# A change to a kernel

A Trainium2 kernel in Tile. Each change is traced through the code before it is run; then its result is given, and at the end why.

## The inputs

From the reference program:

~~~python
D_MODEL = 1024
BATCH = 1
SEQ = 256
DEPTH = 1
N_META = 16
DN_HEADS = 4
DN_HEAD_DIM = 128
DN_WIDTH = DN_HEADS * DN_HEAD_DIM
DN_CONV = 4
DN_CHUNK = 64
SB_HEADS = 8
SB_HEAD_DIM = 64
SB_WIDTH = SB_HEADS * SB_HEAD_DIM
SB_BLOCK = 128
N_BRANCH = 2
IN_COLS = 4 * DN_WIDTH + 2 * DN_HEADS + 3 * SB_WIDTH + N_BRANCH * D_MODEL
SPLIT_POINTS = [3 * DN_WIDTH, 4 * DN_WIDTH, 4 * DN_WIDTH + DN_HEADS, 4 * DN_WIDTH + 2 * DN_HEADS,
                4 * DN_WIDTH + 2 * DN_HEADS + 3 * SB_WIDTH]
COL_DN_V0 = 2 * DN_WIDTH
COL_SB_V0 = 4 * DN_WIDTH + 2 * DN_HEADS + 2 * SB_WIDTH
N_GROUPS = 4
EXPERTS_PER_GROUP = 8
TOP_K_IN_GROUP = 2
EXPERT_FF = 256
DEEPNORM_ALPHA = (2.0 * DEPTH) ** 0.25
DEEPNORM_BETA = (8.0 * DEPTH) ** -0.25
LN_EPS = 1e-5
RMS_EPS = 1e-6
kernel_name = "hybrid_gdn_stickbreak_hiermoe_block"
~~~

The reference program's inputs, by name, type and shape:

~~~text
x: float32 [1, 256, 1024]
meta_tokens: float32 [16, 1024]
ln_emb_g: float32 [1024]
ln_emb_b: float32 [1024]
w_in: float32 [1, 1024, 5640]
b_gate: float32 [1, 2, 1024]
dn_conv_w: float32 [1, 4, 1536]
dn_a_log: float32 [1, 4]
dn_dt_bias: float32 [1, 4]
dn_norm_g: float32 [1, 128]
w_branch_dn: float32 [1, 512, 1024]
w_branch_sb: float32 [1, 512, 1024]
w_out: float32 [1, 1024, 1024]
ln1_g: float32 [1, 1024]
ln1_b: float32 [1, 1024]
router_group_w: float32 [1, 1024, 4]
router_group_b: float32 [1, 4]
router_expert_w: float32 [1, 4, 1024, 8]
router_expert_b: float32 [1, 4, 8]
expert_w_gate: float32 [1, 4, 8, 1024, 256]
expert_w_up: float32 [1, 4, 8, 1024, 256]
expert_w_down: float32 [1, 4, 8, 256, 1024]
ln2_g: float32 [1, 1024]
ln2_b: float32 [1, 1024]
~~~

## The kernel

This version passes the check below. Parts that the changes do not touch are left out, as marked.

~~~python
from contextlib import ExitStack
import concourse.bass as bass
import concourse.tile as tile
from concourse import mybir
from concourse._compat import with_exitstack
F32 = mybir.dt.float32
F32R = mybir.dt.float32r
BF16 = mybir.dt.bfloat16
I32 = mybir.dt.int32
U32 = mybir.dt.uint32
AF = mybir.ActivationFunctionType
ALU = mybir.AluOpType
AX = mybir.AxisListType
PSUM = bass.MemoryType.PSUM
P = 128
D = 1024
KT = 8
NM = 16
NT = 256
L = NM + NT
HD = 4
HS = 8
NG = 4
EG = 8
NE = NG * EG
FF = 256
CAP = 64
QC = 32
NSLOT = 2 * NT
GU_EX, DN_EX = 4, 3
GU_EE, GU_MP = 2, 1
# ... lines 32 to 43 stand in the diff
NEG = -1.0e30
def f32(ap):
    return ap.bitcast(F32)
def bc(ap, shape):
    return ap.broadcast_to(shape)
def weave(fill, *chains):
    done = [0.0] * len(chains)
    live = [True] * len(chains)
    for _ in fill:
        for i, (g, n) in enumerate(chains):
            done[i] += n
            while live[i] and done[i] >= 1.0:
                done[i] -= 1.0
                live[i] = next(g, "end") != "end"
def drain(g):
    for _ in g:
        pass
@with_exitstack
def block_kernel(ctx: ExitStack, tc: tile.TileContext, io, out, dbg=None):
    nc = tc.nc
    V, A, G, T, S = nc.vector, nc.scalar, nc.gpsimd, nc.tensor, nc.sync
    ctx.enter_context(tc.manual_schedule(engines={mybir.EngineType.Pool}))
    A.preload_act_table_set("silu_and_others")
    const = ctx.enter_context(tc.tile_pool(name="const", bufs=1))
    psp_cm = tc.tile_pool(name="psp", bufs=1, space=PSUM)
    psp = psp_cm.__enter__()
    PB = {"acc": 2, "gd": 3, "sb": 3}
    def ps(tag, name):
        return psp.tile([P, 512], F32, tag=tag, bufs=PB[tag], name=name)
    def v4(t):
        return t.rearrange("p (h t) -> p h t", h=HD)
    late_cm = tc.tile_pool(name="late", bufs=1)
    lt = ctx.enter_context(late_cm)
    rg = ctx.enter_context(tc.tile_pool(name="rg", bufs=1, reuse_waits="tile"))
    br_cm = tc.tile_pool(name="br", bufs=1)
    br = br_cm.__enter__()
    ht_cm = tc.tile_pool(name="ht", bufs=1)
    ht = ht_cm.__enter__()
    pools = {"hx": ctx.enter_context(tc.tile_pool(name="hx", bufs=1, side="right", reuse_waits="tile"))}
    glp = ctx.enter_context(tc.tile_pool(name="glp", bufs=1, side="right", reuse_waits="tile"))
    x0_cm = tc.tile_pool(name="x0", bufs=1)
    x0 = x0_cm.__enter__()
    hx = pools["hx"].tile([P, 2048], F32, name="h1", tag="rd", bufs=1).rearrange("p (t d) -> p t d", t=2)
    xt = [hx[:, t, :] for t in range(2)]
    xm = x0.tile([NM, D], F32, name="xm")
    rows = x0.tile([P, P], F32, name="rows")
    S.dma_start(xm, io["meta_tokens"])
    S.dma_start(xt[0], io["x"][:P, :])
    A.dma_start(rows[0:8, :], io["ln_emb_g"].rearrange("(r p) -> r p", p=P))
    S.dma_start(xt[1], io["x"][P:, :])
    A.dma_start(rows[8:16, :], io["ln_emb_b"].rearrange("(r p) -> r p", p=P))
    A.dma_start(rows[16:64, :], io["dn_conv_w"].rearrange("j (r p) -> (j r) p", p=P))
    A.dma_start(rows[64:80, :], io["b_gate"].rearrange("j (r p) -> (j r) p", p=P))
    A.dma_start(rows[80:81, :], io["dn_norm_g"].rearrange("(r p) -> r p", p=P))
    NROW = 81
    RB = const.tile([56, 256], F32R, name="RB")
    lnr = ht.tile([56, 256], F32, name="lnr")
    lnh = ht.tile([56, 256], F32R, name="lnh")
    sel = const.tile([56, 24], F32R, name="sel")
    self_ = ht.tile([56, 24], F32, name="self_")
    asc = ht.tile([56, 1], F32, name="asc")
    wba = ht.tile([P, KT, 8], F32, name="wba")
    alog = ht.tile([P, HD], F32, name="alog")
    dtb = ht.tile([P, HD], F32, name="dtb")
    ident = const.tile([P, P], F32, name="ident")
    G.memset(ident, 0.0)
    G.affine_select(ident, ident, pattern=[[-1, P]], compare_op=ALU.not_equal, fill=1.0, base=0, channel_multiplier=1)
# ... lines 111 to 118 left out
    G.affine_select(le, le, pattern=[[1, P]], compare_op=ALU.is_ge, fill=0.0, base=0, channel_multiplier=-1)
    gt = ht.tile([P, P], F32, name="gt")
    G.memset(gt, 1.0)
    G.affine_select(gt, gt, pattern=[[-1, P]], compare_op=ALU.is_gt, fill=0.0, base=0, channel_multiplier=1)
    ones = ht.tile([P, P], F32, name="ones")
    G.memset(ones, 1.0)
    def same(t, b, n):
        t = t.rearrange("p (r j) -> p r j", j=b)
        G.affine_select(t, t, pattern=[[-b, n // b], [0, b]], compare_op=ALU.is_ge, fill=0.0, base=0, channel_multiplier=1)
        G.affine_select(t, t, pattern=[[b, n // b], [0, b]], compare_op=ALU.is_ge, fill=0.0, base=b - 1, channel_multiplier=-1)
# ... lines 129 to 139 left out
    def row_stats(st, n, name):
# ... lines 141 to 143 left out
        G.tensor_scalar(r[:n], mv[:n, 1:2], LN_EPS, None, op0=ALU.add)
# ... lines 145 to 157 left out
    T.transpose(ptr[:, :NROW], rows[:NROW, :], ident[:NROW, :NROW])
# ... lines 159 to 167 left out
    for k in range(KT):
        pt = ps("gd" if k % 2 else "sb", f"pt{k}")
        for xa, n, c0 in ((xt[0], P, NM), (xm, NM, 0), (xt[1], P, NM + P)):
            T.transpose(pt[:, c0:c0 + n], xa[:n, k * P:(k + 1) * P], ident[:n, :n])
# ... lines 172 to 175 left out
        else:
            V.tensor_scalar(hf, pt[:, :L], gcol(k), bcol(k), op0=ALU.mult, op1=ALU.add)
# ... lines 178 to 183 left out
    def load_split(src, name, pool=None, bufs=WB, sub=None):
# ... lines 185 to 189 left out
        S.dma_start(raw, src)
# ... lines 191 to 194 left out
        T.matmul(pt, lh, rh, start=first, stop=False)
        T.matmul(pt, lh, rl, start=False, stop=False)
        T.matmul(pt, ll, rh, start=False, stop=last)
    w_in = io["w_in"].rearrange("(k p) c -> p k c", p=P)
    todo, split = [], []
    def columns(c0, n, n0, use):
        todo.extend((c0 + j * P, n0, use, j) for j in range(n // P))
# ... lines 202 to 219 left out
    idb = const.tile([P, P], BF16, name="idb")
# ... lines 221 to 225 left out
    def masks():
        G.memset(hsel, 1.0)
        G.affine_select(hsel, hsel, pattern=[[-16, HD]], compare_op=ALU.is_ge, fill=0.0, base=0, channel_multiplier=1)
        G.affine_select(hsel, hsel, pattern=[[16, HD]], compare_op=ALU.is_ge, fill=0.0, base=15, channel_multiplier=-1)
        yield
        G.tensor_sub(lt_, le, ident)
        G.tensor_copy(ltb, lt_)
        G.tensor_sub(ltm, lem, ident[:64, :64])
        yield
        G.tensor_copy(idb, ident)
        G.tensor_scalar(negu, gt, NEG, None, op0=ALU.mult)
# ... lines 237 to 239 left out
        for b, m in off.items():
            v, o = (t.rearrange("p (r c j) -> p r c j", c=2, j=b // 2) for t in (m, ones))
            G.affine_select(v, o, pattern=[[b, P // b], [256, 2], [0, b // 2]], compare_op=ALU.is_ge, fill=0.0, base=b // 2 - 1 - 256, channel_multiplier=-1)
            if b < P:
                G.affine_select(v, v, pattern=[[-b, P // b], [0, 2], [0, b // 2]], compare_op=ALU.is_ge, fill=0.0, base=0, channel_multiplier=1)
# ... lines 245 to 247 left out
        G.affine_select(n2, n2, pattern=[[-1, P]], compare_op=ALU.not_equal, fill=1.0, base=0, channel_multiplier=1)
# ... lines 249 to 253 left out
    def conv_use(r):
        def use(pt, j):
            y = qkv[:, r + j, :]
            A.activation(y, pt[:, :L], AF.Identity, scale=ccol(3, r + j))
            for s in (1, 2, 3):
                V.scalar_tensor_tensor(y[:, s:], pt[:, :L - s], ccol(3 - s, r + j), y[:, s:], op0=ALU.mult, op1=ALU.add)
            A.activation(y, y, AF.Silu)
        return use
    zT = mx.tile([P, 4, NT], F32, name="zT")
# ... lines 263 to 265 left out
    odT = [br.tile([P, HD, NT], F32R, name=f"od{n}") for n in "hl"]
    sqT = mx.tile([P, 4, NT], F32, name="sqT")
# ... lines 268 to 272 left out
    osT = [br.tile([P, 4, NT], F32R, name=f"os{n}") for n in "hl"]
# ... lines 274 to 281 left out
    def sv_use(pt, j):
# ... lines 283 to 285 left out
        for i, (n, c0) in enumerate(((P, NM), (P, NM + P), (NM, 0))):
            T.transpose(pt2[:n, i * P:(i + 1) * P], t[:, c0:c0 + n], ident)
        cs = slice(j * P, (j + 1) * P)
        for i in range(2):
            A.copy(sv[i][:, cs], pt2[:, i * P:(i + 1) * P])
            A.copy(svm[i][32 * i:32 * i + NM, cs], pt2[:NM, 2 * P:3 * P])
    gate = br.tile([P, 16, NT], F32, name="gate")
# ... lines 293 to 314 left out
    baT = mx.tile([8, 64 + NT], F32, name="baT")
    A.copy(baT[:, 64:], pba[:8, NM:L])
    A.copy(baT[:, :64].rearrange("p (h t) -> p h t", h=HD), bc(pba[:8, None, :NM], [8, HD, NM]))
    pbt = ps("gd", "pbt")
    for c in range(2):
        T.transpose(pbt[:, c * 8:c * 8 + 8], baT[:, 64 + c * P:64 + (c + 1) * P], ident[:8, :8])
    T.transpose(pbt[:64, 16:24], baT[:, :64], ident[:8, :8])
# ... lines 322 to 327 left out
    V.tensor_add(aa[:, :8].rearrange("p (c h) -> p c h", c=2), pb2[:, :, 4:], bc(dtb[:, None, :], [P, 2, HD]))
# ... lines 329 to 331 left out
    V.tensor_mul(jm, jm, bc(hsel[:, None, :], [64, 2, HD]))
    V.tensor_reduce(bb[:64, 8:9], jm[:, 0, :], axis=AX.X, op=ALU.add)
    V.tensor_reduce(aa[:64, 8:9], jm[:, 1, :], axis=AX.X, op=ALU.add)
# ... lines 335 to 342 left out
    def gating():
# ... lines 344 to 346 left out
        V.tensor_copy(xin[:, 2, :8].rearrange("p (c h) -> p c h", c=2), bc(alog[:, None, :], [P, 2, HD]))
# ... lines 348 to 350 left out
        V.tensor_reduce(xin[:64, 2, 8:9], je, axis=AX.X, op=ALU.add)
# ... lines 352 to 363 left out
        for d in (15, 13, 11, 9, 7, 5, 3):
            V.scalar_tensor_tensor(poly, poly, 1.0 / d, z2, op0=ALU.add, op1=ALU.mult)
        V.scalar_tensor_tensor(poly, poly, 1.0, zz, op0=ALU.add, op1=ALU.mult)
        V.tensor_scalar_mul(poly, poly, 2.0)
        V.scalar_tensor_tensor(poly, aa, 0.0, poly, op0=ALU.max, op1=ALU.add)
# ... lines 369 to 377 left out
    def invert(n, nh, mtf, name, box):
        bufs = 1 if n == 64 else 2
        def pst(nm):
            return ps("gd", f"{nm}{name}")[:n, :nh * n].rearrange("p (h t) -> p h t", h=nh)
        def level(b):
            mb = mx.tile([n, nh, n], F32R, name=f"mb{b}{name}", tag=f"mb{n}", bufs=2 * bufs)
            G.tensor_tensor(mb, mtf, bc(off[b][:n, None, :n], [n, nh, n]), op=ALU.mult)
# ... lines 385 to 387 left out
        V.tensor_mul(pT, mtf, bc(n2[:n, None, :n], [n, nh, n]))
        p0 = pst("i0")
        for h in range(nh):
            T.transpose(p0[:, h, :], f32(pT[:, h, :]), ident[:n, :n])
# ... lines 392 to 417 left out
        V.tensor_sub(xo, bc(ident[:n, None, :n], [n, nh, n]), pe_)
# ... lines 419 to 428 left out
    def meta(box):
# ... lines 430 to 433 left out
        T.transpose(pk[:64, :P], kTm, ident)
# ... lines 435 to 446 left out
        V.tensor_scalar(coef4, hsel, coefm, None, op0=ALU.mult)
# ... lines 448 to 461 left out
        V.tensor_add(mtfm[:, 0, :], mtfm[:, 0, :], ident[:64, :64])
# ... lines 463 to 469 left out
        T.transpose(pv[:64, P:2 * P], vTm, ident)
# ... lines 471 to 481 left out
    def local(c, box):
        tok = slice(NM + c * P, NM + (c + 1) * P)
        Aall = mx.tile([P, HD, P], F32, name=f"Aall{c}", tag="gtmp", bufs=2)
        gc = gg[:, 4 * c:4 * c + 4]
        V.tensor_mul(Aall, bc(gt[:, None, :], [P, HD, P]), bc(gc[:, :, None], [P, HD, P]))
        pD = v4(ps("gd", f"pD{c}"))
        for h in range(HD):
            T.matmul(pD[:, h, :], Aall[:, h, :], le, start=True, stop=False)
            T.matmul(pD[:, h, :], idb, negu, start=False, stop=True)
# ... lines 491 to 493 left out
        V.tensor_mul(Es, E, bc(lt_[:, None, :], [P, HD, P]))
        yield
        pk = v4(ps("gd", f"pk{c}"))
        for h in range(HD):
            T.transpose(pk[:, h, :], kT(h)[:, tok], ident)
# ... lines 499 to 502 left out
        if c == 0:
            kd = mx.tile([P, HD, P], F32, name=f"kd{c}")
            V.tensor_mul(kd, pk, bc(esuf(c)[:, :, None], [P, HD, P]))
# ... lines 506 to 518 left out
        V.tensor_add(mtf, mtf, bc(ident[:, None, :], [P, HD, P]))
# ... lines 520 to 525 left out
        for h in range(HD):
            T.transpose(pq[:, h, :], qT(h)[:, tok], ident)
# ... lines 528 to 530 left out
        V.tensor_scalar(rq, rq, RMS_EPS, float(P), op0=ALU.add, op1=ALU.mult)
        G.tensor_tensor(rq, rq, mhalf, op=ALU.pow)
        yield
        pv = v4(ps("gd", f"pv{c}"))
        for h in range(HD):
            T.transpose(pv[:, h, :], vT(h)[:, tok], ident)
        vsc = mx.tile([P, HD, P], F32, name=f"vsc{c}", tag="vsc", bufs=2)
        V.tensor_mul(vsc, pv, bc(vs[:, :, None], [P, HD, P]))
# ... lines 539 to 544 left out
    def scan_state(c, st, box):
        kd, rq, s, tT, vsc, QL = box[0]
        St = st[-1]
        tok = slice(NM + c * P, NM + (c + 1) * P)
# ... lines 549 to 551 left out
        for h in range(HD):
            V.scalar_tensor_tensor(vsc[:, h, :], pkS[:, h, :], nedec[:, 4 * c + h:4 * c + h + 1], vsc[:, h, :], op0=ALU.mult, op1=ALU.add)
# ... lines 554 to 558 left out
        V.tensor_mul(vt, pvp, bc(s[:, :, None], [P, HD, P]))
# ... lines 560 to 566 left out
        if c == 0:
# ... lines 568 to 571 left out
            for h in range(HD):
                V.scalar_tensor_tensor(Sn[:, h, :], St[:, h, :], etot(c)[:, h:h + 1], pS[:, h, :], op0=ALU.mult, op1=ALU.add)
# ... lines 574 to 584 left out
        V.tensor_scalar(sso, sso, 1.0 / P, RMS_EPS, op0=ALU.mult, op1=ALU.add)
        G.tensor_tensor(sso, sso, mhalf, op=ALU.pow)
# ... lines 587 to 591 left out
        for h in range(HD):
            T.transpose(poT[:, h, :], o[:, h, :], ident)
        of = mx.tile([P, HD, P], F32, name=f"of{c}", tag="gtmp", bufs=2)
# ... lines 595 to 597 left out
        if dbg and "odT" in dbg:
            S.dma_start(dbg["odT"][:, :, c * P:(c + 1) * P], of)
        yield
    def both(a, b):
        live = [a, b]
# ... lines 603 to 615 left out
    def stick_breaking():
        for j in range(4):
            po = ps("sb", f"po{j}")
            for e in range(2):
                h = 2 * j + e
                r = slice(64 * e, 64 * e + 64)
                pz = ps("sb", f"pz{h}")
                for c, (c0, n) in enumerate(((0, N0), (N0, N1))):
                    T.matmul(pz[:, c0:c0 + n], sqT[r, j, c * P:(c + 1) * P], skT[r, j, :n], start=True, stop=False)
                    T.matmul(pz[:, c0 + n - P:c0 + n], idb, negm, start=False, stop=True)
# ... lines 626 to 629 left out
                for c0, n in ((0, N0), (N0, N1)):
                    k_ = kp[:, c0:c0 + n][:, ::-1]
                    V.tensor_tensor_scan(k_, k_, bc(one1, [P, n]), 1.0, op0=ALU.mult, op1=ALU.mult)
                    V.tensor_mul(sg[:, c0 + NM:c0 + n - 1], sg[:, c0 + NM:c0 + n - 1], kp[:, c0 + NM + 1:c0 + n])
# ... lines 634 to 638 left out
                for i, c0 in enumerate((NM, N0 + NM, N0 + NM + P)):
                    T.transpose(pw[:, i * P:(i + 1) * P], sg[:, c0:c0 + P], ident)
                T.transpose(pw[:64, 3 * P:4 * P], wm, ident)
# ... lines 642 to 645 left out
                hc = slice(64 * h, 64 * h + 64)
                T.matmul(po[r, :P], sv[0][:, hc], wT[:, 0, :], start=True, stop=False)
                T.matmul(po[r, :P], svm[0][:, hc], wTm, start=False, stop=True)
                T.matmul(po[r, P:NT], sv[0][:, hc], wT[:, 1, :], start=True, stop=False)
                T.matmul(po[r, P:NT], sv[1][:, hc], wT[:, 2, :], start=False, stop=False)
                T.matmul(po[r, P:NT], svm[1][:, hc], wTm, start=False, stop=True)
                yield
            osf = mx.tile([P, NT], F32, name=f"osf{j}", tag="osf", bufs=2)
            A.copy(osf, po[:, :NT])
            A.copy(osT[0][:, j, :], osf)
            V.tensor_sub(osT[1][:, j, :], osf, f32(osT[0][:, j, :]))
            if dbg and "osT" in dbg:
                S.dma_start(dbg["osT"][:, j, :], osf)
    def parameter_rows():
# ... lines 660 to 665 left out
        for i in (0, 32):
            G.affine_select(self_, self_, pattern=[[-1, 24]], compare_op=ALU.not_equal, fill=1.0, base=-i, channel_multiplier=1)
        for i, v in ((40, ALPHA), (32, 1.0), (8, ALPHA)):
            G.affine_select(asc, asc, pattern=[[0, 1]], compare_op=ALU.is_ge, fill=v, base=-i, channel_multiplier=1)
        for i, nm in enumerate(("ln1_g", "ln1_b", "ln2_g", "ln2_b", "ln_emb_g", "ln_emb_b")):
            for r in (0, 32):
                S.dma_start(lnr[r + 4 * i:r + 4 * i + 4, :], io[nm].rearrange("(n c) -> n c", n=4))
        V.tensor_scalar(lnr, lnr, asc, None, op0=ALU.mult)
# ... lines 674 to 677 left out
    def row(pt, i, n, start, stop):
        for q in range(2):
            c = 4 * i + 2 * n + q
            T.matmul(pt[:, q * NT:(q + 1) * NT], bc(sel[:, c:c + 1], [56, P]), RB, start=start, stop=stop)
# ... lines 682 to 689 left out
    S.dma_start(wr[:, :, :NG], io["router_group_w"].rearrange("(k p) c -> p k c", p=P))
    for g in range(NG):
        S.dma_start(wr[:, :, NG + g * EG:NG + (g + 1) * EG], io["router_expert_w"][g].rearrange("(k p) e -> p k e", p=P))
# ... lines 693 to 709 left out
    def load_gu(*es):
        for e in es:
            if e < NE:
                raw[e] = [unit("gu", f"gu{e}").rearrange("p (a k f) -> p a k f", a=2, k=KT), None]
                for a_, nm in enumerate(("expert_w_gate", "expert_w_up")):
                    S.dma_start(raw[e][0][:, a_], io[nm][e].rearrange("(p k) f -> p k f", k=KT))
    def load_dn(*es):
        for e in es:
            if e < NE:
                raw[e][1] = unit("rd", f"dn{e}").rearrange("p (r d) -> p r d", r=2)
                S.dma_start(raw[e][1], io["expert_w_down"][e].rearrange("(p r) d -> p r d", r=2))
# ... lines 721 to 723 left out
    mgT = [tl.tile([P, KT, NT], F32R, name=f"mg{n}") for n in "hl"]
# ... lines 725 to 737 left out
    S.dma_start(ln1r[:KT, :], io["ln1_g"].rearrange("(r p) -> r p", p=P))
    S.dma_start(ln1r[KT:, :], io["ln1_b"].rearrange("(r p) -> r p", p=P))
# ... lines 740 to 744 left out
    def router():
        S.dma_start(bias[:, :NG], io["router_group_b"].partition_broadcast(P))
        S.dma_start(bias[:, NG:], io["router_expert_b"].partition_broadcast(P))
        S.dma_start(g1, io["ln1_g"].rearrange("(p k) -> p k", k=KT))
        S.dma_start(b1, io["ln1_b"].rearrange("(p k) -> p k", k=KT))
        plc = ps("gd", "plc")
        T.transpose(plc[:, :2 * KT], ln1r, ident[:2 * KT, :2 * KT])
        ln1c = tl.tile([P, 2 * KT], F32, name="ln1c")
        A.copy(ln1c, plc[:, :2 * KT])
        for i, (o, c) in enumerate(((wrb, KT), (wr, 0))):
            G.tensor_tensor(o, wr, bc(ln1c[:, c:c + KT][:, :, None], [P, KT, NG + NE]), op=ALU.mult)
            V.tensor_reduce(wrk[:, i, :], o.rearrange("p k c -> p c k"), axis=AX.X, op=ALU.add)
        pws = ps("gd", "pws")[:, :2 * (NG + NE)].rearrange("p (i c) -> p i c", i=2)
        T.matmul(pws, bc(one1, [P, P]), wrk, start=True, stop=True)
        V.tensor_add(bias, bias, pws[:, 0, :])
        V.tensor_copy(wsum, pws[:, 1, :])
    def residual(n):
        for i, op in ((4, ALU.mult), (5, ALU.add)):
# ... lines 763 to 769 left out
    for f in range(0, KT, 2):
        ws = [(weights(f), odT), (weights(f + 1), osT)]
        for j in range(2):
            cs = slice(j * P, (j + 1) * P)
            pts = []
            for b, ((wh, wl), o_) in enumerate(ws):
                pt = ps("acc" if b else "sb", f"pbr{f + j}_{b}")
                for k in range(4):
                    mm3(pt[:, :NT], wh[:, k, cs], wl[:, k, cs], o_[0][:, k, :], o_[1][:, k, :], k == 0, k == 3)
                pts.append(pt)
            t0 = tl.tile([P, NT], F32, name=f"m0{f + j}", tag="m0", bufs=2)
            t1 = tl.tile([P, NT], F32, name=f"m1{f + j}", tag="m1", bufs=2)
            V.tensor_mul(t0, pts[0][:, :NT], gate[:, f + j, :])
            V.tensor_mul(t1, pts[1][:, :NT], gate[:, 8 + f + j, :])
            (G if f + j in POOL_ADD else V).tensor_tensor(t0, t0, t1, op=ALU.add)
# ... lines 785 to 791 left out
    xn_cm = tc.tile_pool(name="xn", bufs=1, reuse_waits="tile")
    xn = ctx.enter_context(xn_cm)
# ... lines 794 to 800 left out
    spill = nc.dram_tensor("spill", (NT, D), F32).ap()
    def logits_half(t, n):
        pt = ps("sb", f"h1T{t}{n}")
        for k in range(4):
            T.transpose(pt[:, k * P:(k + 1) * P], h1[t][:, (4 * n + k) * P:(4 * n + k + 1) * P], ident)
# ... lines 806 to 810 left out
    def logits(t, pool):
# ... lines 812 to 815 left out
        V.tensor_scalar(nmr, nmu, r, None, op0=ALU.mult)
        V.scalar_tensor_tensor(lg[:, t], wsum, nmu, plgs[t], op0=ALU.mult, op1=ALU.add)
        V.scalar_tensor_tensor(lg[:, t], lg[:, t], r, bias, op0=ALU.mult, op1=ALU.add)
        route(t)
        A.activation(h1[t], h1[t], AF.Identity, bias=nmr, scale=r)
        for l_, n in ((xnh, "h"), (xnl, "l")):
            l_.append(pool.tile([P, 1024], F32R, name=f"xn{n}{t}", tag=f"xn{t}{n}").rearrange("p (k q) -> p k q", k=KT))
        A.dma_start(spill[t * P:(t + 1) * P, :], h1[t])
        A.copy(xnh[t], hv[t])
        if t == 0:
            low(G, 0, slice(0, 4))
# ... lines 827 to 829 left out
    G.iota(desc, [[-1, EG]], base=EG, channel_multiplier=0, allow_small_or_imprecise_dtypes=True)
# ... lines 831 to 834 left out
    def gap(t):
# ... lines 836 to 838 left out
        V.tensor_reduce(dm[:, t, :], m0, axis=AX.X, op=ALU.add)
    def route(t):
# ... lines 841 to 844 left out
        d3 = bc(desc[:, None, :], [P, NG, EG])
        x3 = lambda m: bc(m[:, :, None], [P, NG, EG])
        V.tensor_reduce(gm[:, t, :], gl, axis=AX.X, op=ALU.max)
        a, b, og = s_("ga", NG), s_("gb", 1), s_("go", NG)
        V.scalar_tensor_tensor(a, gl, gm[:, t, :], desc[:, :NG], op0=ALU.is_equal, op1=ALU.mult)
        V.tensor_reduce(b, a, axis=AX.X, op=ALU.max)
        V.tensor_scalar(og, a, b, None, op0=ALU.is_equal)
        x, ms = el, []
        for i in range(2):
            m, a, b, o = s_(f"m{i}", NG), s_("a"), s_("b", NG), s_("o")
            V.tensor_reduce(m, x, axis=AX.X, op=ALU.max)
            V.tensor_tensor(v3(a), x, x3(m), op=ALU.is_equal)
            V.tensor_tensor(v3(a), v3(a), d3, op=ALU.mult)
            V.tensor_reduce(b, v3(a), axis=AX.X, op=ALU.max)
            V.tensor_tensor(v3(o), v3(a), x3(b), op=ALU.is_equal)
            V.tensor_tensor(v3(AA[:, i, t, :]), v3(o), x3(og), op=ALU.mult)
            ms.append(m)
            if i == 0:
                x = v3(s_("x"))
                V.scalar_tensor_tensor(x, v3(o), NEG, el, op0=ALU.mult, op1=ALU.add)
# ... lines 865 to 869 left out
    for n in range(2):
        pts = [ps("acc", f"pw{n}_{t}") for t in range(2)]
        ns = slice(n * 512, (n + 1) * 512)
        if n:
            ws = [weights(12)] + [load_split(*stream[13 + i], wo, 3, G if 13 + i in POOL_SUB else V) for i in range(3)]
            load_gu(0, 1, 2, 3)
            load_dn(0, 1, 2)
        steps = [(t, i) for t in range(2) for i in range(4)] if n else [(t, i) for i in range(4) for t in range(2)]
        for t, i in steps:
            wh, wl = ws[i] if n else weights(8 + i)
            ts_ = slice(t * P, (t + 1) * P)
            for k in range(2):
                kk = 2 * i + k
                mm3(pts[t], mgT[0][:, kk, ts_], mgT[1][:, kk, ts_], wh[:, k, :], wl[:, k, :], kk == 0, kk == KT - 1)
            if i == 3:
                V.scalar_tensor_tensor(h1[t][:, ns], h1[t][:, ns], ALPHA, pts[t], op0=ALU.mult, op1=ALU.add)
                V.bn_stats(st1[t][:, n, :], h1[t][:, ns])
                if n == 0:
                    logits_half(t, 0)
                elif t == 0:
                    logits(t, xn)
    wo_cm.__exit__(None, None, None)
    mo = ctx.enter_context(tc.tile_pool(name="mo", bufs=1, reuse_waits="tile"))
    rtm = f32(lt.tile([P, 1024], F32R, name="rtm", tag="wr0"))
    rtn = [0]
    def rt(name, *dims, n=P, dt=F32, at=None):
        size = 1
        for d in dims:
            size *= d
        words = (size + 1) // 2 if dt == BF16 else size
        if at is None:
            at = rtn[0]
            rtn[0] += words
        r = rtm[:n, at:at + words]
        if dt != F32:
            r = r.bitcast(dt)
        if len(dims) == 3:
            r = r.rearrange("p (a b c) -> p a b c", a=dims[0], b=dims[1])
        elif len(dims) == 2:
            r = r.rearrange("p (a b) -> p a b", a=dims[0])
        return r
    ms = tc.manual_schedule(engines={mybir.EngineType.PE, mybir.EngineType.Activation, mybir.EngineType.DVE})
    ms.__enter__()
    logits(1, xn)
    oneb = rt("oneb", P, dt=BF16)
    G.memset(oneb, 1.0)
    offs = rt("offs", 1 + NE)
    G.memset(offs[:, 0:1], 1.0)
    iot = rt("iot", NSLOT)
    G.iota(iot, [[1, NSLOT]], base=1, channel_multiplier=0, allow_small_or_imprecise_dtypes=True)
    tl_cm.__exit__(None, None, None)
    psp_cm.__exit__(None, None, None)
    pools["ee"] = ctx.enter_context(tc.tile_pool(name="ee", bufs=1, side="right", reuse_waits="tile"))
    load_dn(3)
    load_gu(4, 5)
    load_dn(4, 5)
    pools["mp"] = ctx.enter_context(tc.tile_pool(name="mp", bufs=1, reuse_waits="tile"))
    load_gu(6)
    psm = ctx.enter_context(tc.tile_pool(name="psm", bufs=1, space=PSUM, reuse_waits="tile"))
    def pm(tag, name):
        return psm.tile([P, 512], F32, tag=tag, bufs=2 if tag == "g" else 1, name=name)
    gl = lg[:, :, :NG]
    def warm_up(src, n, name):
        pwm = pm("g", name)
        for _ in range(n):
            T.matmul(pwm[:src.shape[1], :P], src, ident, start=True, stop=True)
    def r2(name, n=1):
        return rt(name, 2, n)
    pr = pm("y", "pr")
    T.matmul(pr[:, :NE], ltb, asb[:, 0, :], start=True, stop=True)
    T.matmul(pr[:, NE:2 * NE], oneb, asb[:, 0, :], start=True, stop=False)
    warm_up(lg.rearrange("p t c -> p (t c)"), NW1, "pwm1")
# ... lines 942 to 947 stand in the diff
    V.tensor_copy(rkc[:, :2, :].rearrange("p a e -> p (a e)"), pr[:, :2 * NE])
# ... lines 949 to 955 stand in the diff
    V.scalar_tensor_tensor(pos, rk, float(CAP), pos, op0=ALU.is_lt, op1=ALU.mult)
    at_q2 = rtn[0]
    q2, psel = rt("q2", 2, 2, NE), rt("psel", 2, 2)
    V.tensor_mul(q2, AA, bc(pos[:, None, :, :], [P, 2, 2, NE]))
    V.tensor_reduce(psel, q2, axis=AX.X, op=ALU.add)
    xp = ctx.enter_context(tc.tile_pool(name="xp", bufs=1, side="right", reuse_waits="tile"))
    XS = xp.tile([P, KT, NSLOT + CAP], F32, name="XS")
    S2 = lt.tile([P, 1024], F32R, name="S2", tag="wr1").rearrange("p (t s) -> p t s", t=2)
    S1 = [S2[:, t, :] for t in range(2)]
    px = {}
    def slot_map(c):
        cs_ = slice(c * NT, (c + 1) * NT)
        for t in range(2):
            s_ = S1[t][:, cs_]
            V.tensor_scalar(s_, iot[:, cs_], psel[:, 0, t:t + 1], None, op0=ALU.is_equal)
            V.scalar_tensor_tensor(s_, iot[:, cs_], psel[:, 1, t:t + 1], f32(s_), op0=ALU.is_equal, op1=ALU.add)
    def one_part(c, k, n, t):
        T.matmul(px[c, k], (xnh if n == "h" else xnl)[t][:, k, :], S1[t][:, c * NT:(c + 1) * NT],
                 start=n == "h" and t == 0, stop=n == "l" and t == 1)
    def gather(c, k, tag):
        pt = pm(tag, f"px{c}{k}").rearrange("p (k s) -> p k s", k=2)
        for i in range(2):
            px[c, k + i] = pt[:, i, :]
            for n in "hl":
                for t in range(2):
                    one_part(c, k + i, n, t)
    def affine(dst, src, k, eng):
        if eng is A:
            A.activation(dst, src, AF.Identity, bias=b1[:, k:k + 1], scale=g1[:, k:k + 1])
        else:
# ... lines 986 to 998 stand in the diff
        off_ = nc.values_load(offi[0:1, e:e + 1], engines=(et,), min_val=0, max_val=min(NSLOT, e * CAP)) if e else 0
        win = XS[:, :, bass.ds(off_ + part * w, w)] if e else XS[:, :, part * w:part * w + w]
        (A.copy if eng is A else V.tensor_copy)(xsd[u, part][:, :, w * i:w * i + w], win)
    slot_map(0)
    offi = mo.tile([1, NE], I32, name="offi")
    V.tensor_scalar_add(offi, offs[:1, :NE], -1.0)
# ... lines 1005 to 1014 stand in the diff
        for t in range(2):
            one_part(0, k, "h", t)
    for ks in (range(4), range(4, 8)):
        for t in range(2):
            for k in ks:
                one_part(0, k, "l", t)
    for k, eng in enumerate((A, A, A, V, A, V, V, V)):
        gathered(0, k, eng)
    for i in range(4):
        slots(0, i, V if i % 2 else A)
    slot_map(1)
    cmax = rt("cmax", 9, n=1)
    cmi = mo.tile([1, 9], I32, name="cmi")
    V.tensor_reduce(cmax[:, :8], cnt.rearrange("p (q c) -> p q c", c=4), axis=AX.X, op=ALU.max)
    V.tensor_reduce(cmax[:, 8:], cmax[:, :8], axis=AX.X, op=ALU.max)
    V.tensor_copy(cmi, cmax)
    def rest():
        for i in range(2):
            pt = pm("ty"[i], f"pg1s{i}")
            row(pt, 0, i, True, True)
            for t in range(2):
                x_ = h1[t][:, i * 512:(i + 1) * 512]
                V.tensor_tensor(x_, x_, pt, op=ALU.mult)
        gap(1)
        t0 = rt("mrk0", 2, NE, at=at_pos)
        V.scalar_tensor_tensor(t0, rk, 1.0, asb, op0=ALU.add, op1=ALU.mult)
        V.tensor_scalar_add(mrk, t0, -1.0)
        ge, gp = r2("ge", NG), r2("gp")
        V.tensor_sub(ge, gl, bc(gm, [P, 2, NG]))
        A.activation(ge, ge, AF.Sigmoid, scale=-1.0)
        ws_ = []
        for i in range(2):
            w_ = r2(f"w{i}")
            A.activation(w_, dm, AF.Sigmoid, scale=(1.0, -1.0)[i])
            ws_.append(w_)
        A.activation(r2("warmed"), dm, AF.Silu)
        for i in range(2):
            q, a = rt(f"qr{i}", 2, NE, at=at_q2 + 2 * NE * i), r2(f"rs{i}")
            V.scalar_tensor_tensor(q, rk, 1.0, AA[:, i], op0=ALU.add, op1=ALU.mult)
            V.tensor_reduce(a, q, axis=AX.X, op=ALU.add)
            for t in range(2):
                V.tensor_scalar(rhs[:, 2 * i + t, :], iot[:, :CAP], a[:, t, :], None, op0=ALU.is_equal)
        V.reciprocal(ge, ge)
        V.tensor_scalar_add(ge, ge, -1.0)
        V.tensor_reduce(gp, ge, axis=AX.X, op=ALU.add)
        V.reciprocal(gp, gp)
        for i, w_ in enumerate(ws_):
            V.tensor_mul(w_, w_, gp)
            V.tensor_mul(CW[i], AA[:, i], bc(w_, [P, 2, NE]))
        V.tensor_add(cov, CW[0], CW[1])
        V.scalar_tensor_tensor(cov, rk, float(CAP), cov, op0=ALU.is_ge, op1=ALU.mult)
    mrk = mo.tile([P, 2, NE], BF16, name="mrk")
# ... lines 1067 to 1073 stand in the diff
    two = lambda t: [t[:, i * NT:(i + 1) * NT] for i in range(2)]
    sct = two(lt.tile([P, 1024], F32R, name="sc", tag="wr2"))
# ... lines 1076 to 1083 stand in the diff
            for e, c in cols_of(u):
# ... lines 1085 to 1097 stand in the diff
        prk = pm("t", "prk")
        for t in range(2):
            T.matmul(prk[:NE, t * P:(t + 1) * P], mrk[:, t, :], idb, start=True, stop=True)
        A.copy(rkT, prk[:NE, :NT])
# ... lines 1102 to 1113 stand in the diff
        hv = gst[(u + part) % 2].rearrange("p (q r) -> p r q", r=2)
        pt = ptd.pop((u, part))
        for r in range(2):
# ... lines 1117 to 1129 stand in the diff
    def scatter(u, n, part=0, ts=(0, 1)):
# ... lines 1131 to 1137 stand in the diff
    def overflow(t, hT, ow):
        S.dma_start(ow[:, :1024], spill[t * P:(t + 1) * P, :])
        for k4 in range(2):
            pt = pm("g", f"opt{t}{k4}")
            for k in range(4):
                T.transpose(pt[:, k * P:(k + 1) * P], ow[:, :1024].rearrange("p (q k) -> p k q", k=KT)[:, 4 * k4 + k, :], ident)
            for k in range(4):
                affine(hT[:, 4 * k4 + k, :], pt[:, k * P:(k + 1) * P], 4 * k4 + k, V)
        with tc.For_i(0, NE, 1) as e:
            one = bass.ds(e, 1)
            V.tensor_copy(occ, cov[:, t, one])
            og = pm("g", f"og{t}")
            for k2 in range(0, KT, 2):
                ogu = ow[:, :1024].rearrange("p (i k f) -> p i k f", k=2, i=2)
                for i, nm in enumerate(("expert_w_gate", "expert_w_up")):
                    S.dma_start(ogu[:, i], io[nm][one].rearrange("o (p k) f -> p (o k) f", k=KT)[:, k2:k2 + 2, :])
                for k in range(2):
                    T.matmul(og, hT[:, k2 + k, :], ogu[:, :, k, :], start=k2 + k == 0, stop=k2 + k == KT - 1)
            oo = f32(xn.tile([P, 1024], F32R, name=f"oh{t}", tag="xn0h"))[:, :512]
            oh = oo[:, :FF]
            A.activation(oh, og[:, :FF], AF.Silu)
            V.scalar_tensor_tensor(oh, og[:, FF:], occ, oh, op0=ALU.mult, op1=ALU.mult)
            pt = pm("t", f"ot{t}")
            for r in range(2):
                T.transpose(pt[:, r * P:(r + 1) * P], oh.rearrange("p (q r) -> p r q", r=2)[:, r, :], ident)
            oT = oo[:, FF:].rearrange("p (a b) -> p a b", a=2)
            A.copy(oT.rearrange("p a b -> p (a b)"), pt[:, :NT])
            for n in range(2):
                cs_ = slice(n * 512, (n + 1) * 512)
                odn = ow[:, 1024:].rearrange("p (r d) -> p r d", r=2)
                S.dma_start(odn, io["expert_w_down"][one].rearrange("o (p r) d -> p (o r) d", r=2)[:, :, cs_])
# ... lines 1169 to 1204 stand in the diff
                gather(1, k, tag)
                for i in range(2):
                    gathered(1, k + i, A if k % 4 else V)
        most = nc.values_load(cmi[0:1, u:u + 1], engines=three, min_val=0, max_val=NT)
        with tc.If(most > QC):
            for i in range(4):
                slots(u, i, V if i % 2 else A, 1)
            gate_up(u, 1)
        if u == 0:
            rest()
        n1 = e0 + 7
        load_gu(*((n1, n1 + 1, n1 + 2, n1 + 3) if n1 + 4 < NE - 1 else (n1,)))
        if u == 0:
            for t in range(2):
                for n in range(2):
                    residual_add(n, t)
            load_dn(6)
            weigh()
            ranks()
        if n1 == NE - 1:
            load_dn(NE - 4, NE - 3, NE - 2)
# ... lines 1226 to 1250 stand in the diff
            ow = unit("rd", "ow")
            hT = f32(lt.tile([P, 1024], F32R, name="hT", tag="wr0").rearrange("p (k s) -> p k s", k=KT))
            for t_ in range(2):
                overflow(t_, hT, ow)
# ... lines 1255 to 1296 stand in the diff
    "dn_conv_w": (4, 1536), "dn_a_log": (HD,), "dn_dt_bias": (HD,), "dn_norm_g": (P,), "w_branch_dn": (512, D),
    "w_branch_sb": (512, D), "w_out": (D, D), "ln1_g": (D,), "ln1_b": (D,), "router_group_w": (D, NG),
    "router_group_b": (NG,), "router_expert_w": (NG, D, EG), "router_expert_b": (NE,),
    "expert_w_gate": (NE, D, FF), "expert_w_up": (NE, D, FF), "expert_w_down": (NE, FF, D), "ln2_g": (D,), "ln2_b": (D,),
}
def kernel(**inputs):
    import numpy as np
    import concourse.bacc as bacc
    from concourse.bass_utils import run_bass_kernel_spmd
    nc = bacc.Bacc("TRN2", target_bir_lowering=False, num_devices=1, dynamic_dma_scratch_size=1024)
    arrays, io = {}, {}
    for name, shape in _SHAPES.items():
        a = np.ascontiguousarray(np.asarray(inputs[name]).reshape(shape))
        arrays[name] = a
        io[name] = nc.dram_tensor(name, shape, mybir.dt.from_np(a.dtype), kind="ExternalInput").ap()
    out = nc.dram_tensor("out", (NT, D), F32, kind="ExternalOutput").ap()
    with tile.TileContext(nc) as tc:
        block_kernel(tc, io, out)
    r = run_bass_kernel_spmd(nc, [arrays], core_ids=[0])
    return r.results[0]["out"].reshape(1, NT, D)
~~~

## The check

Each version is built for the chip and then run in the instruction-level simulator with its race detector on. The run must end, and the outputs must be finite and agree with the reference within bounds. A version can fail by a data race, a semaphore race, a deadlock, NaN or inf, wrong values, a read of memory that it has not written, or a refusal by the build. The simulator fills memory that was never written with NaN and refuses most reads of bytes that still belong to an earlier tile. Tile gives a tile its slot at its first write; tiles of one tag take their slots in the order in which the code first writes them, while other ready work may be reordered; a deadlock over slots is found when the kernel is built. The race detector takes semaphore waits and drains, with what follows from them, as order. Queue order serves between TensorE's matmuls and transposes, except in the row-tile case below; on another engine it does not order a compute instruction's write after an earlier compute instruction's read, whatever the distance. It also counts as data races, when nothing orders them, two engines on one PSUM bank and 32-partition quadrant, reads included; two matmuls from different row tiles of one tiling mode into one bank and quadrant; and two Pool instructions in which different Q7 cores both read or both write the same 16 partitions, the cores being counted from each operand's start partition. A wait on an engine's compute instruction covers its earlier compute instructions. Most reads of SBUF or PSUM bytes last written under another tensor's name are refused, padding included.

## Change 1, to the kernel above

~~~diff
--- before.py
+++ after.py
@@ -32,12 +32,12 @@
 WB = 3
 WR = 3
 DVE_SUB = (6, 8, 10)
-NW1 = 6
+NW1 = 9
 POOL_SUB = (1, 3)
 POOL_ADD = ()
 RT_AT = 2
 XR_AT = (0, 6)
-NW2 = 4
+NW2 = 13
 LN_EPS = 1e-5
 RMS_EPS = 1e-6
 ALPHA = 2.0 ** 0.25
@@ -942,6 +942,7 @@
     T.matmul(pr[:, NE:2 * NE], ltb, asb[:, 1, :], start=False, stop=True)
     T.matmul(pr[:, 2 * NE:3 * NE], oneb, asb[:, 0, :], start=True, stop=False)
     T.matmul(pr[:, 2 * NE:3 * NE], oneb, asb[:, 1, :], start=False, stop=True)
+    warm_up(ident, NW2, "pwm2")
     rkc = rt("rkc", 3, NE)
     V.tensor_scalar_min(rkc[:, 2, :], pr[:, 2 * NE:3 * NE], float(CAP))
     V.tensor_tensor_scan(offs[:, 1:], bc(one1, [P, NE]), rkc[:, 2, :], 1.0, op0=ALU.mult, op1=ALU.add)
@@ -949,7 +950,6 @@
     rk = rkc[:, :2, :]
     cnt = rt("cnt", NE, n=1)
     A.copy(cnt, pr[:1, 2 * NE:3 * NE])
-    warm_up(rkc.rearrange("p a e -> p (a e)"), NW2, "pwm2")
     at_pos = rtn[0]
     pos = rt("pos", 2, NE)
     V.tensor_add(pos, rk, bc(offs[:, None, :NE], [P, 2, NE]))
@@ -986,13 +986,11 @@
             eng.tensor_scalar(dst, src, g1[:, k:k + 1], b1[:, k:k + 1], op0=ALU.mult, op1=ALU.add)
     def gathered(c, k, eng):
         affine(XS[:, k, c * NT:(c + 1) * NT], px[c, k], k, eng)
-    units = [(tuple(range(q, q + 4)), QC) for q in range(0, NE - 4, 4)]
+    units = [tuple(range(q, q + 4)) for q in range(0, NE, 4)]
     NQ = len(units)
-    units += [((2 * j, 2 * j + 1), CAP) for j in range(NE // 2 - 2, NE // 2)]
     xsd = {}
     def slots(u, i, eng, part=0):
-        es, w = units[u]
-        e = es[i]
+        e, w = units[u][i], QC
         if i == 0:
             xsd[u, part] = f32(lt.tile([P, 1024], F32R, name=f"xs{u}{part}", tag=f"wr{(u + part) % 2 if u + part else 2}").rearrange("p (k s) -> p k s", k=KT))
         et = mybir.EngineType.Activation if eng is A else mybir.EngineType.DVE
@@ -1005,10 +1003,10 @@
     low(V, 1, slice(0, 4))
     low(V, 0, slice(4, 8))
     low(V, 1, slice(4, 8))
-    smod = mo.tile([P, 3], F32, name="smod")
-    for w, c, b in ((CAP, 0, 0), (QC, 1, 0), (QC, 2, QC)):
-        for i in range(0, P, w):
-            G.iota(smod[i:i + w, c:c + 1], [[0, 1]], base=b, channel_multiplier=1, allow_small_or_imprecise_dtypes=True)
+    smod = mo.tile([P, 2], F32, name="smod")
+    for c in range(2):
+        for i in range(0, P, QC):
+            G.iota(smod[i:i + QC, c:c + 1], [[0, 1]], base=c * QC, channel_multiplier=1, allow_small_or_imprecise_dtypes=True)
     G.memset(XS[:, :, NSLOT:], 0.0)
     for k, tag in enumerate(("g", "g", "t", "y", "y00", "y01", "y10", "y11")):
         px[0, k] = pm(tag, f"px0{k}")[:, :NT]
@@ -1067,7 +1065,7 @@
     rkT = mo.tile([NE, NT], BF16, name="rkT")
     CW = [mo.tile([P, 2, NE], F32, name=f"cw{i}") for i in range(2)]
     cov = mo.tile([P, 2, NE], F32, name="cov")
-    cs = mo.tile([P, 2 * NQ + 2], F32, name="cs")
+    cs = mo.tile([P, 2 * NQ], F32, name="cs")
     rhs = glp.tile([P, 512], F32, name="rh", tag="gl", bufs=1)[:, :4 * CAP].rearrange("p (i s) -> p i s", i=4)
     hd = []
     occ = mo.tile([P, 1], F32, name="occ")
@@ -1076,8 +1074,7 @@
     gst = two(f32(xn.tile([P, 1024], F32R, name="gs", tag="xn1l")))
     pgd, pyd, ptd = {}, {}, {}
     def cols_of(u):
-        es, w = units[u]
-        return [(e, slice(w * i, w * i + w)) for i, e in enumerate(es)]
+        return [(e, slice(QC * i, QC * i + QC)) for i, e in enumerate(units[u])]
     def gate_up(u, part=0):
         pgd[u, part] = pm("g", f"pg{u}{part}")
         for k in range(KT):
@@ -1085,13 +1082,12 @@
                 T.matmul(pgd[u, part][c, :], xsd[u, part][:, k, c], raw[e][0][:, :, k, :], start=k == 0, stop=k == KT - 1)
     def weigh():
         pt = pm("y", "pcs")
-        for o, n_, e0, c0, w in ((0, NQ, 0, 0, QC), (NQ, NQ, 0, QC, QC), (2 * NQ, 2, NE - 4, 0, CAP)):
-            n = P // w
+        for o, c0 in ((0, 0), (NQ, QC)):
             for i in range(2):
                 for t in range(2):
-                    for c in range(n):
-                        T.matmul(pt[w * c:w * c + w, o:o + n_], rhs[:, 2 * i + t, c0:c0 + w], CW[i][:, t, e0 + c:e0 + c + n * n_ - n + 1:n], start=t + i == 0, stop=t + i == 2)
-        V.tensor_copy(cs, pt[:, :2 * NQ + 2])
+                    for c in range(4):
+                        T.matmul(pt[QC * c:QC * c + QC, o:o + NQ], rhs[:, 2 * i + t, c0:c0 + QC], CW[i][:, t, c::4], start=t + i == 0, stop=t + i == 2)
+        V.tensor_copy(cs, pt[:, :2 * NQ])
         both = glp.tile([P, 512], F32, name="hd", tag="gl", bufs=1).rearrange("p (i r s) -> p i r s", i=2, r=2)
         hd.extend(both[:, i] for i in range(2))
     def ranks():
@@ -1102,12 +1098,11 @@
     def scatter_map(u, part=0):
         pt = ptd[u, part] = pm("t", f"pt{u}{part}")
         for e, c in cols_of(u):
-            T.matmul(pt[c, NT:], bc(idb[:NE, e:e + 1], [NE, units[u][1]]), rkT, start=True, stop=True)
-        i = 0 if units[u][1] == CAP else 1 + part
-        V.tensor_scalar(sct[(u + part) % 2], pt[:, NT:], smod[:, i:i + 1], None, op0=ALU.is_equal)
+            T.matmul(pt[c, NT:], bc(idb[:NE, e:e + 1], [NE, QC]), rkT, start=True, stop=True)
+        V.tensor_scalar(sct[(u + part) % 2], pt[:, NT:], smod[:, part:part + 1], None, op0=ALU.is_equal)
     def activate(u, part=0):
         pg, gs = pgd.pop((u, part)), gst[(u + part) % 2]
-        i = u + part * NQ if units[u][1] == QC else NQ + u
+        i = u + part * NQ
         A.activation(gs, pg[:, :FF], AF.Silu)
         V.scalar_tensor_tensor(gs, pg[:, FF:], cs[:, i:i + 1], gs, op0=ALU.mult, op1=ALU.mult)
     def turn(u, part=0):
@@ -1117,13 +1112,13 @@
             T.transpose(pt[:, r * P:(r + 1) * P], hv[:, r, :], ident)
         A.copy(hd[(u + part) % 2], pt[:, :NT].rearrange("p (r s) -> p r s", r=2))
     yyn = [0]
-    def down(u, n, tag, part=0):
+    def down(u, n, tag, part=0, at=None):
         py = pm(tag, f"py{u}{n}{part}")
         for r in range(2):
             for e, c in cols_of(u):
                 T.matmul(py[c, :], hd[(u + part) % 2][:, r, c], raw[e][1][:, r, n * 512:(n + 1) * 512], start=r == 0, stop=r == 1)
-        yy = xn.tile([P, 1024], F32R, name=f"yy{u}{n}{part}", tag=("xn0h", "xn0l", "xn1h")[yyn[0] % 3]).rearrange("p (a b) -> p a b", a=2)
-        yyn[0] += 1
+        yy = xn.tile([P, 1024], F32R, name=f"yy{u}{n}{part}", tag=("xn0h", "xn0l", "xn1h")[yyn[0] % 3 if at is None else at]).rearrange("p (a b) -> p a b", a=2)
+        yyn[0] += at is None
         A.copy(yy[:, 0, :], py)
         V.tensor_sub(yy[:, 1, :], py, f32(yy[:, 0, :]))
         pyd[u, n, part] = yy
@@ -1131,7 +1126,7 @@
         yy = pyd[u, n, part]
         for t in ts:
             for p_ in range(2):
-                T.matmul(y[t][n], sct[(u + part) % 2][:, t * P:(t + 1) * P], yy[:, p_, :], start=False, stop=p_ == 1 and u == len(units) - 1)
+                T.matmul(y[t][n], sct[(u + part) % 2][:, t * P:(t + 1) * P], yy[:, p_, :], start=False, stop=p_ == 1 and part == 0 and u == NQ - 1)
     def residual_add(n, t):
         T.matmul(y[t][n], ident, h1[t][:, n * 512:(n + 1) * 512], start=True, stop=False)
         row(y[t][n], 1, n, False, False)
@@ -1169,36 +1164,12 @@
                 for r in range(2):
                     T.matmul(y[t][n], oT[:, r, :], odn[:, r, :], start=False, stop=False)
     y = [[pm(f"y{t}{n}", f"y{t}{n}") for n in range(2)] for t in range(2)]
-    NU = len(units)
     three = (mybir.EngineType.PE, mybir.EngineType.Activation, mybir.EngineType.DVE)
     def next_slots(u):
-        if u < NU:
-            for i in range(len(units[u][0])):
-                slots(u, i, V if i % 2 else A)
-    def pairs(a):
-        b = a + 1
-        gate_up(a)
-        next_slots(b)
-        scatter_map(a)
-        activate(a)
-        gate_up(b)
-        turn(a)
-        scatter_map(b)
-        activate(b)
-        turn(b)
-        overflow_all()
-        second_rows()
-        down(a, 0, "y")
-        down(a, 1, "g")
-        scatter(a, 0)
-        down(b, 0, "y")
-        scatter(a, 1)
-        down(b, 1, "g")
-        for t in range(2):
-            for n in range(2):
-                scatter(b, n, ts=(t,))
+        for i in range(4):
+            slots(u, i, V if i % 2 else A)
     def four(u):
-        e0 = units[u][0][0]
+        e0 = units[u][0]
         gate_up(u)
         if u == 0:
             for k, tag in ((0, "t"), (2, "y"), (4, "t"), (6, "y")):
@@ -1226,25 +1197,36 @@
         scatter_map(u)
         activate(u)
         turn(u)
-        next_slots(u + 1)
-        for n in range(2):
-            down(u, n, "yg"[n])
-        for n in range(2):
-            scatter(u, n)
-        with tc.If(most > QC):
-            scatter_map(u, 1)
-            activate(u, 1)
-            turn(u, 1)
+        if u + 1 < NQ:
+            next_slots(u + 1)
             for n in range(2):
-                down(u, n, "yg"[n], 1)
+                down(u, n, "yg"[n])
             for n in range(2):
-                scatter(u, n, 1)
+                scatter(u, n)
+            second(u, most)
+        else:
+            second_rows()
+            for n in range(2):
+                down(u, n, "yg"[n])
+            second(u, most)
+            for n in range(2):
+                scatter(u, n)
         if n1 + 4 < NE - 1:
             load_dn(n1, n1 + 1, n1 + 2, n1 + 3)
         else:
             load_dn(n1)
             if n1 < NE - 1:
                 load_gu(NE - 4, NE - 3, NE - 2)
+        if u == NQ - 2:
+            overflow_all()
+    def second(u, most):
+        with tc.If(most > QC):
+            scatter_map(u, 1)
+            activate(u, 1)
+            turn(u, 1)
+            for n in range(2):
+                down(u, n, "yg"[n], 1, yyn[0] % 3)
+                scatter(u, n, 1)
     def overflow_all():
         most = nc.values_load(cmi[0:1, 8:9], min_val=0, max_val=NT)
         with tc.If(most > CAP):
@@ -1255,42 +1237,44 @@
     g2b2 = []
     def second_rows():
         g2b2.extend(f32(lt.tile([P, 1024], F32R, name=f"{n}2s", tag=t)) for n, t in (("g", "wr0"), ("b", "wr1")))
-        for i, n, tag in ((2, 0, "g"), (3, 0, "y"), (2, 1, "g"), (3, 1, "y")):
+        for i, n, tag in ((2, 0, "t"), (3, 0, "y"), (2, 1, "t"), (3, 1, "y")):
             pt = pm(tag, f"ln2{i}{n}")
             row(pt, i, n, True, True)
             A.copy(g2b2[i - 2][:, n * 512:(n + 1) * 512], pt)
     for u in range(NQ):
         four(u)
-    pairs(NQ)
     g2, b2 = g2b2
     st2 = [const.tile([P, 2, 6], F32, name=f"st2{t}", tag="st", bufs=3) for t in range(2)]
     mv2, nm2, rs2, nr2 = (const.tile([P, 2, w], F32, name=f"{n}2") for n, w in (("mv", 2), ("nm", 1), ("rs", 1), ("nr", 1)))
     hx = unit("rd", "o").rearrange("p (t d) -> p t d", t=2)
     def quarter(t, n):
         return hx[:, t, :][:, n * 512:(n + 1) * 512], slice(n * 512, (n + 1) * 512)
-    for t in range(2):
-        for n in range(2):
+    def stt(t, n, step):
+        o, ns = quarter(t, n)
+        if step == 0:
+            V.scalar_tensor_tensor(o, y[t][n], nm2[:, t, :], g2[:, ns], op0=ALU.add, op1=ALU.mult)
+        else:
+            V.scalar_tensor_tensor(o, o, rs2[:, t, :], b2[:, ns], op0=ALU.mult, op1=ALU.add)
+            S.dma_start(out[t * P:(t + 1) * P, ns], o)
+    for n in range(2):
+        for t in range(2):
             V.bn_stats(st2[t][:, n, :], y[t][n])
+    for t in (1, 0):
         V.bn_aggr(mv2[:, t, :], st2[t])
         G.tensor_scalar(rs2[:, t, :], mv2[:, t, 1:2], LN_EPS, None, op0=ALU.add)
         G.tensor_tensor(rs2[:, t, :], rs2[:, t, :], mhalf[:, :1], op=ALU.pow)
         V.tensor_scalar_mul(nm2[:, t, :], mv2[:, t, 0:1], -1.0)
-        if t == 0:
-            for n in range(2):
-                o, ns = quarter(t, n)
-                V.scalar_tensor_tensor(o, y[t][n], nm2[:, t, :], g2[:, ns], op0=ALU.add, op1=ALU.mult)
-    V.tensor_mul(nr2[:, 1, :], nm2[:, 1, :], rs2[:, 1, :])
+    stt(0, 0, 0)
+    V.tensor_scalar(nr2[:, 1, :], nm2[:, 1, :], rs2[:, 1, :], None, op0=ALU.mult)
     o, ns = quarter(1, 1)
     A.activation(o, y[1][1], AF.Identity, bias=nr2[:, 1, :], scale=rs2[:, 1, :])
-    G.tensor_tensor(o, o, g2[:, ns], op=ALU.mult)
+    stt(0, 0, 1)
+    V.tensor_mul(o, o, g2[:, ns])
     G.tensor_tensor(o, o, b2[:, ns], op=ALU.add)
     A.dma_start(out[P:, ns], o)
-    for t, n in ((0, 0), (0, 1), (1, 0)):
-        o, ns = quarter(t, n)
-        if t:
-            V.scalar_tensor_tensor(o, y[t][n], nm2[:, t, :], g2[:, ns], op0=ALU.add, op1=ALU.mult)
-        V.scalar_tensor_tensor(o, o, rs2[:, t, :], b2[:, ns], op0=ALU.mult, op1=ALU.add)
-        S.dma_start(out[t * P:(t + 1) * P, ns], o)
+    for t, n in ((0, 1), (1, 0)):
+        for step in range(2):
+            stt(t, n, step)
     ms.__exit__(None, None, None)
 _SHAPES = {
     "x": (NT, D), "meta_tokens": (NM, D), "ln_emb_g": (D,), "ln_emb_b": (D,), "w_in": (D, 5640), "b_gate": (2, D),
~~~

### Trace

1. Hunks in order.
- NW1 6→9, NW2 4→13: more warm-up matmuls into tag "g".
- `warm_up(ident, NW2, "pwm2")` moves before the `pr` readers; its source becomes `ident`.
- `units`: eight fours of width QC, so NQ = 8; `slots` uses w = 32.
- `smod` [P,3]→[P,2], `cs` → [P,16]; `cols_of`, `weigh`, `scatter_map`, `activate` lose the CAP case.
- `down` gains `at`, which fixes the yy tag among xn0h/xn0l/xn1h.
- `scatter`: stop on part 0 of u = 7.
- `pairs` is removed. `four(7)` runs `second_rows`, down, `second`, scatter. `overflow_all` follows `four(6)`.
- `second_rows`: PSUM tag "g"→"t".
- The LN2 tail is reordered; one multiply moves G→V.

2. Warm-up. `pwm[:128, :128]` from `ident` against `ident`, fp32, start and stop set; `ident` is written at the top. pwm2 is a "g" tile, `pr` a "y" tile, so no bank is shared with the V and A reads of `pr`. With bufs 2, pwm1 and pwm2 hold both slots and have no readers, so px00 and px01 take the slots afterwards. Legal.

3. Shapes. `cmi` has 9 entries: eight groups of four and the total; u = 0..7 fits. `smod` iotas start at 0, 32, 64, 96 with bases 0 and 32, the old columns 1 and 2. `weigh`: `CW[i][:, t, c::4]` has 8 columns (c=3: 3, 7, …, 31) and fills `o:o+8` for o = 0, 8. The o=8 `start` clears bits only after all four accumulating matmuls of o=0 in that quadrant are issued. The Trainium skill, PSUM — Partial Sum Buffer, states that `first_mm` clears bits, not data, so columns 0..7 survive. `activate` reads i = u + 8·part ≤ 15. In `slots`, e=31, part 1: 512 + 32 + 32 = 576 = NSLOT + CAP, exactly the width of XS.

4. Loads, with `n1 = e0 + 7`.
- u=0..4: n1 = 7..23, n1+4 < 31, so gu and dn up to 26.
- u=5: n1 = 27; gu 27, dn 27, then gu 28, 29, 30.
- u=6: n1 = 31; gu 31, dn 28..30, dn 31.
- u=7: n1 = 35; `if e < NE` drops every load.
All four experts of `four(7)` are loaded. `ow = unit("rd", "ow")` is now requested in u=6 after dn31. `pairs` likewise had dn28..31 live at `overflow_all()`. The body of `unit` is left out, so the slot count is not formed.

5. yy tags, main path. `yyn` rises by 2 per unit, because part-1 calls pass `at`. Unit u uses tag indices 2u%3 and (2u+1)%3; `second` uses (2u+2)%3, the third one.
- u=0: 0, 1; second 2.
- u=3: 0, 1; second 2.
- u=7: 14%3 = 2, 15%3 = 0; second 16%3 = 1.
In `four(7)` the two part-0 yy tiles stay live across the If until `scatter(7, n)`. Does the If ask for one of their tags? It asks for xn0l only, last held by yy(6,1,0) (13%3 = 1), which `scatter(6,1)` has read. Inside, both n use xn0l, but `scatter(u, n, 1)` follows each `down`, so n=0 is read before n=1 is written. No cycle.

6. sct, gst, hd in the last unit. Part 0 of u=7 uses index 1, part 1 index 0. The delayed `scatter(7, n)` reads `sct[1]`, and the If writes only `sct[0]`, `gst[0]`, `hd[0]`. `hd[1]` is consumed by both downs before the If. y accumulation: part-1 matmuls carry start=False, stop=False, and the closing matmuls come last in TensorE queue order with stop set.

7. wr tags. xs(u,0) takes wr(u%2) and xs(u,1) takes wr((u+1)%2); wr2 holds `sc`. xs(7,0) is on wr1, written in `four(6)` after xs(6,1) is read by `gate_up(6,1)`. `overflow_all` at the end of `four(6)` takes hT on wr0. The previous holder xs(6,0) was read by `gate_up(6)`, so wr0 is free. Then xs(7,1) takes wr0 inside the If of `four(7)`. `second_rows` writes g2s (wr0) and b2s (wr1) after both gate-ups of unit 7, and `second(7)` allocates no wr tile. The order is consistent.

8. rtm also carries tag wr0. Which `rt` views are read late? `mhalf`, `cs`, `cov`, `occ`, `cmi`, `offi` and `smod` are not `rt` views in the printed lines. `rest()` at u=0 is the last printed user, and the first wr0 xs tile is xs(1,1) or xs(2,0). That part is unchanged.

9. Overflow's xn0h. `oo` has tag xn0h, requested after `second(6)`. Unit 6 used indices 0 and 1, with second on 2, and all are scattered by then. Next yy(7,1,0) takes xn0h after the loop. PSUM "g" for `og` and the transposes: pg(6,0) and pg(6,1) are consumed. "t": pt(6,·) is consumed by `turn`. Its matmuls into y use start=False, stop=False, in the middle of the open group.

10. PSUM "g" in `four(7)`, bufs 2: pg70, pg71 (inside the If), then `down(7,1,"g")`. pg71 is read only in `second(7)`, which comes later. Is py(7,1,0) stuck? It needs one slot, and pg70 is freed by `activate(7)` beforehand; this is the pattern of every earlier unit too. If `second_rows` still took "g", its two tiles would cycle through while pg71 is held; moved to "t", the first waits only for pt70, whose last reader is the `A.copy` in `turn(7)`, and the second for the first to be copied out. Counting "g" allocations in unit 7 gives pg70, pg71, py710, py711. Under strict rotation these land on A, B, A, B: py710 follows pg70, and py711 follows pg71 after `activate(7,1)`. Both waits point backwards in program order. Tag "y": ln230, ln231, py700, py701, each copied out before the next.

11. Removed block. `pairs` carried `overflow_all` and `second_rows`, both re-placed, and no hand-written waits. Its gate-up of width 64 is replaced by parts 0 and 1, with ranks 0..31 and 32..63 from `smod`, gated by `cmi[7]`.

12. LN2 tail. `st2` uses two of three "st" slots. All four `bn_stats` precede both `bn_aggr`. `nm2` and `rs2` are written for t = 1, 0 before any use. `nr2 = nm2·rs2` uses a [P,1] fp32 pointer scalar in SBUF, which is legal. Quarter (1,1): A normalises, V multiplies by g2, G adds b2 with SBUF operands only, and A stores. Quarters (0,0), (0,1), (1,0) compute (y−μ)·g, then ·rs + b, and each is stored once. Do two engines meet on a bank? A reads y11, whose V reader `bn_stats` precedes it through the chain `bn_aggr` → `nm2` → `nr2`, on which A waits. The other V reads hit y00, y01 and y10, which are separate tags and banks. The operands of `V.tensor_mul` both start at partition 0.

13. Weighing. No printed line shows a fault. The riskiest new access is the part-0 state of unit 7 (yy on xn1h and xn0h, `sct[1]`) held across `second(7, most)`, with pg71 held up to it. It is closed by `down(u, n, "yg"[n], 1, yyn[0] % 3)`, which selects xn0l, and by the "t" tags in `second_rows`. The remaining uncertainty is the "rd" slot count in the unseen `unit`, now requested one unit earlier. The version is expected to pass.

Verdict before the run: it passes the check (chance of passing: 77 in 100).

### Result

The version passed the check. It also gave the right result on a Trainium2 chip.

## Why change 1 passed

A near version deadlocked:

~~~text
DeadlockException: Deadlock detected!
Tile opt00_5905 (needed by I-5901, BassTileConditionalBlock from kernel.py::1231) is waiting for a slot of tag 'g' of pool 'psm' (bufs=2); only 1 of that tag's slots is held (by pg71_5843), but this control-flow block can't start until as many are free as its body uses.
If the tiles on a line above must be live at the same time, raise bufs= for their tag or give some of them another tag.
  line 1296, in kernel: with tile.TileContext(nc) as tc:
~~~

From that version to this one:

~~~diff
--- before.py
+++ after.py
@@ -1206,5 +1206,4 @@
             second(u, most)
         else:
-            overflow_all()
             second_rows()
             for n in range(2):
@@ -1219,4 +1218,6 @@
             if n1 < NE - 1:
                 load_gu(NE - 4, NE - 3, NE - 2)
+        if u == NQ - 2:
+            overflow_all()
     def second(u, most):
         with tc.If(most > QC):
@@ -1237,5 +1238,5 @@
     def second_rows():
         g2b2.extend(f32(lt.tile([P, 1024], F32R, name=f"{n}2s", tag=t)) for n, t in (("g", "wr0"), ("b", "wr1")))
-        for i, n, tag in ((2, 0, "g"), (3, 0, "y"), (2, 1, "g"), (3, 1, "y")):
+        for i, n, tag in ((2, 0, "t"), (3, 0, "y"), (2, 1, "t"), (3, 1, "y")):
             pt = pm(tag, f"ln2{i}{n}")
             row(pt, i, n, True, True)
~~~

The easiest break is tag "g" of `psm`, bufs 2, in the last unit. `gate_up(7, 1)` allocates pg71 under `If(most > QC)`, and only `activate(u, 1)` in `second(7, most)` reads it, so one "g" slot stays held through most of `four(7)`.

The near version called `overflow_all()` inside that span. The message states the rule for this block: it can't start until as many "g" slots are free as its body uses. The body of `If(most > CAP)` takes "g" for `opt{t}{k4}` and `og{t}`. With pg71 held, one slot was free, `opt00` waited, and pg71's reader came after the block.

`if u == NQ - 2: overflow_all()` keeps this version right. It runs after `second(6, most)`, when pg60 and pg61 are read and both slots can be freed. In the earlier passing kernel, `pairs` had no part-1 tile, and both its pg tiles were activated before `overflow_all()`.

`second(7, most)` survives because its body takes one "g" tile, py711, and py710's slot is free. Moving `second_rows` to "t" keeps two more tiles off "g"; the message does not name them, and that edit alone was not run.

The trace in hindsight. Step 9 decided it: at the new `overflow_all` site, "pg(6,0) and pg(6,1) are consumed". It did not state the message's rule about blocks. Steps 10 and 13 credited the "t" tags in `second_rows`, which the message does not name; that edit alone was not run.

Step 10, "strict rotation … py711 follows pg71 after `activate(7,1)`", is false as a reason. By the message, the If of `second` needs its slot free before it starts. pg71 is read inside that block, so the free slot must be py710's.

Steps 4 and 8 rested on left-out lines (`unit`, the definitions of `mhalf` and others). The pass settles the "rd" slot doubt of steps 4 and 13.

Two smaller statements are false, without effect on the verdict. Step 3 calls the ninth entry of `cmi` the total; `V.tensor_reduce(cmax[:, 8:], cmax[:, :8], axis=AX.X, op=ALU.max)` makes it the maximum of the eight. Step 7 gives xs(u,0) the tag wr(u%2) for every u; by `if u + part else 2`, xs(0,0) takes wr2, before `sc`.

To carry over. When a `tc.If` block is moved, list the tiles of each tag its body uses that are still held at the block's start, including tiles whose reader sits in a later block, and check that enough slots of that tag are free before it begins.
